# A change to a kernel

A Trainium2 kernel in Tile. Each change is traced through the code before it is run; then its result is given, and at the end why.

## The inputs

From the reference program:

~~~python
D_MODEL = 1024
BATCH = 1
SEQ = 1024
DEPTH = 1
DEC_BATCH = 8
DEC_SEQ = 1
PAST_LEN = 8192
PAGE_SIZE = 128
GLA_HEADS = 4
GLA_DK = D_MODEL // 2 // GLA_HEADS
GLA_DV = D_MODEL // GLA_HEADS
GLA_KEY_WIDTH = GLA_HEADS * GLA_DK
GLA_VAL_WIDTH = GLA_HEADS * GLA_DV
GATE_RANK = 16
GATE_TAU = 16.0
CHUNK = 64
POOL_WINDOWS = (2, 4, 8, 16)
POOL_GROUPS = 4
POOL_WIDTH = D_MODEL
POOL_GROUP_DIM = POOL_WIDTH // POOL_GROUPS
POOL_HIST = max(POOL_WINDOWS) - 1
N_MEM = 256
XA_HEADS = 4
XA_HEAD_DIM = D_MODEL // XA_HEADS
XA_WIDTH = XA_HEADS * XA_HEAD_DIM
N_BRANCH = 3
BRANCH_WIDTH = D_MODEL
EPS = 1e-6
SPLITS = (GLA_KEY_WIDTH, GLA_KEY_WIDTH, GLA_VAL_WIDTH, GLA_VAL_WIDTH, GATE_RANK,
          POOL_WIDTH, POOL_WIDTH, XA_WIDTH, XA_WIDTH, N_BRANCH * D_MODEL)
N_IN = sum(SPLITS)
kernel_name = 'gla_pool_xattn_hybrid_step'
_drawn_inputs = setup_inputs
def setup_inputs(seed: int = 0) -> dict:
    key = jax.random.key(seed)
    ks = jax.random.split(key, 24)
    f32 = jnp.float32
    nrm = lambda kk, shape, scale: jax.random.normal(kk, shape, f32) * scale
    return {
        'x_prompt': nrm(ks[0], (BATCH, SEQ, D_MODEL), 1.0),
        'x_sample': nrm(ks[1], (DEC_BATCH, DEC_SEQ, D_MODEL), 1.0),
        'mem_prompt': nrm(ks[2], (BATCH, N_MEM, D_MODEL), 1.0),
        'cache_mem_k': nrm(ks[3], (DEPTH, DEC_BATCH, N_MEM, XA_HEADS, XA_HEAD_DIM), 1.0),
        'cache_mem_v': nrm(ks[4], (DEPTH, DEC_BATCH, N_MEM, XA_HEADS, XA_HEAD_DIM), 1.0),
        'state_gla': nrm(ks[5], (DEPTH, DEC_BATCH, GLA_HEADS, GLA_DK, GLA_DV), 1.0),
        'state_pool': nrm(ks[6], (DEPTH, DEC_BATCH, POOL_HIST, POOL_WIDTH), 1.0),
        'w_in': nrm(ks[7], (DEPTH, D_MODEL, N_IN), D_MODEL ** -0.5),
        'w_a2': nrm(ks[8], (DEPTH, GATE_RANK, GLA_KEY_WIDTH), GATE_RANK ** -0.5),
        'b_a': nrm(ks[9], (DEPTH, GLA_KEY_WIDTH), 0.1),
        'gla_gain': 1.0 + nrm(ks[10], (DEPTH, GLA_VAL_WIDTH), 0.1),
        'pool_w': nrm(ks[11], (DEPTH, POOL_GROUPS, POOL_GROUP_DIM, POOL_GROUP_DIM), POOL_GROUP_DIM ** -0.5),
        'pool_scale': 1.0 + nrm(ks[12], (DEPTH, POOL_WIDTH), 0.1),
        'w_mk': nrm(ks[13], (DEPTH, D_MODEL, XA_WIDTH), D_MODEL ** -0.5),
        'w_mv': nrm(ks[14], (DEPTH, D_MODEL, XA_WIDTH), D_MODEL ** -0.5),
        'w_branch': nrm(ks[15], (DEPTH, N_BRANCH, BRANCH_WIDTH, D_MODEL), BRANCH_WIDTH ** -0.5),
        'w_out': nrm(ks[16], (DEPTH, D_MODEL, D_MODEL), D_MODEL ** -0.5),
        'norm_gain': 1.0 + nrm(ks[17], (DEPTH, D_MODEL), 0.1),
        'final_gain': 1.0 + nrm(ks[18], (D_MODEL,), 0.1),
    }
def setup_inputs(seed=0):
    import zlib
    import numpy as np
    out = dict(_drawn_inputs(seed))
    spreads = {}
    factors = {}
    for name, (base, spread) in spreads.items():
        noise = np.random.default_rng([zlib.crc32(name.encode()), seed]).standard_normal(out[name].shape)
        drawn = base * np.exp(spread * noise) if base else spread * noise
        out[name] = __import__('jax').numpy.asarray(drawn.astype(out[name].dtype))
    for name, factor in factors.items():
        out[name] = (out[name] * factor).astype(out[name].dtype)
    return out
~~~

## The kernel

This version passes the check below. Parts that the changes do not touch are left out, as marked.

~~~python
import math
from contextlib import ExitStack
import concourse.bass as bass
import concourse.tile as tile
from concourse import mybir
from concourse.masks import make_identity
from concourse._compat import with_exitstack
F32 = mybir.dt.float32
F32R = mybir.dt.float32r
I32 = mybir.dt.int32
U8 = mybir.dt.uint8
BF16 = mybir.dt.bfloat16
AF = mybir.ActivationFunctionType
ALU = mybir.AluOpType
AX = mybir.AxisListType
P = 128
D = 1024
T = 1024
NS = 8
TT = T + NS
NK = D // P
NH = 4
DK = 128
DV = 256
NM = 256
EPS = 1e-6
TAU = 16.0
CH = ((0, 384), (384, 384), (768, 264))
HT = TT // 2
QT = HT // 2
CT = 256
GATE = 16
NE = 30
NR = 11
WORK_A, WORK_B = 500.0, 100.0
WINDOWS = (2, 4, 8, 16)
HIST = 15
O_Q, O_K, O_V, O_G, O_A, O_U, O_PG, O_XQ, O_XG, O_M = (
    0, 512, 1024, 2048, 3072, 3088, 4112, 5136, 6160, 7184)
EW = 1032
EXP_LN_SET = 6
@with_exitstack
def trunk_kernel(ctx: ExitStack, tc: tile.TileContext,
                 x_p, x_s, mem, ck, cv, st_gla, st_pool, w_in, w_a2, b_a, gla_gain,
                 pool_w, pool_scale, w_mk, w_mv, w_branch, w_out, norm_gain, final_gain,
                 y_p, y_s, o_mk, o_mv, o_gla_p, o_pool_p, o_gla_s, o_pool_s):
    nc = tc.nc
    x_p, x_s, mem = x_p[0], x_s[:, 0, :], mem[0]
    ck, cv, st_gla, st_pool = ck[0], cv[0], st_gla[0], st_pool[0]
    w_in, w_a2, b_a, gla_gain = w_in[0], w_a2[0], b_a[0], gla_gain[0]
    pool_w, pool_scale, w_mk, w_mv = pool_w[0], pool_scale[0], w_mk[0], w_mv[0]
    w_branch, w_out, norm_gain = w_branch[0], w_out[0], norm_gain[0]
    y_p, y_s = y_p[0], y_s[:, 0, :]
    o_mk, o_mv = (o[0, 0].rearrange("m h d -> m (h d)") for o in (o_mk, o_mv))
    o_gla_p, o_pool_p, o_gla_s, o_pool_s = o_gla_p[0, 0], o_pool_p[0, 0], o_gla_s[0], o_pool_s[0]
    nosync = mybir.DependencyInfo(mybir.DependencyClass.NoSync, mybir.DependencyReason.DATA)
    table = {"load": None, "others": [], "exps": [], "new": []}
    def exp_ln_table():
        load = nc.scalar.add_instruction(mybir.InstLoadActFuncSet(
            act_func_set_id=EXP_LN_SET, name=nc.get_next_instruction_name(), engine=nc.scalar.engine,
            ins=[], outs=[]))
        for i in table["others"]:
            tc.add_manual_dep(load.ins, i.ins.name, nosync, reason="table set")
        table["load"], table["others"] = load, []
    def act(out, x, func, **kw):
        i = nc.scalar.activation(out, x, func, **kw)
        if func in (AF.Sigmoid, AF.Silu):
            table["others"].append(i)
            for e in table["exps"]:
                tc.add_manual_dep(i.ins, e.ins.name, nosync, reason="table set")
        else:
            tc.add_manual_dep(i.ins, table["load"].ins.name, nosync, reason="table set")
            table["new"].append(i)
        return i
    def other_table():
        table["exps"], table["new"] = table["new"], []
    exp_ln_table()
    cp = ctx.enter_context(tc.tile_pool(name="cp", bufs=1))
    dr = ctx.enter_context(tc.tile_pool(name="dr", bufs=1, space=bass.MemoryType.DRAM))
    ep = ctx.enter_context(tc.tile_pool(name="ep", bufs=NE))
    wk = ctx.enter_context(tc.tile_pool(name="wk", bufs=1))
    ps = ctx.enter_context(tc.tile_pool(name="ps", bufs=1, space=bass.MemoryType.PSUM))
    ctx.enter_context(tc.manual_schedule(engines={nc.tensor.engine, nc.sync.engine}))
    def PX():
        return ps.tile([P, 512], F32, tag="px", name="px", bufs=6)
    def PZ():
        return ps.tile([P, 512], F32, tag="pz", name="pz", bufs=2)
    def shaped(t, shape):
        n = math.prod(shape)
        t = t[:, :n]
        if len(shape) == 2:
            t = t.rearrange("p (a b) -> p a b", a=shape[0])
        elif len(shape) == 3:
            t = t.rearrange("p (a b c) -> p a b c", a=shape[0], b=shape[1])
        return t
    def E(shape, dt=F32, name="e"):
        return shaped(ep.tile([P, EW], dt, tag="e", name=name), shape)
    def R(shape, dt=F32, name="r"):
        return shaped(wk.tile([P, 512], dt, tag="ring", name=name, bufs=NR), shape)
    def V(shape, dt=F32, name="v"):
        return shaped(wk.tile([P, 512], dt, tag="own", name=name, bufs=4), shape)
    def RAW(name):
        return wk.tile([P, 4, CT], F32, tag="raw", name=name, bufs=3)
    def W2(name, dt=F32R):
        return wk.tile([P, 4, P], dt, tag="w2", name=name, bufs=10)
    def Q(name):
        return wk.tile([P, QT], F32, tag="q", name=name, bufs=5)
    def tiny(w, name="t", bufs=8):
        return wk.tile([P, 16], F32, tag="t", name=name, bufs=bufs)[:, :w]
    ident = cp.tile([P, P], F32, name="ident")
    make_identity(nc, ident)
    nmask = cp.tile([P, P], U8, name="nmask")
    mkf = R([P], name="mkf")
    nc.gpsimd.memset(mkf, 1.0)
    nc.gpsimd.affine_select(out=mkf, in_=mkf, compare_op=ALU.is_ge, fill=0.0,
                            base=-1, pattern=[[-1, P]], channel_multiplier=1)
    nc.vector.tensor_copy(nmask, mkf)
    zeros = cp.tile([P, P], F32, name="zeros")
    nc.gpsimd.memset(zeros, 0.0)
    smask = cp.tile([P, CT], BF16, name="smask")
    nc.gpsimd.memset(smask, 1.0)
    nc.gpsimd.memset(smask.rearrange("p (c t) -> p c t", t=64)[:, :, 0:1], 0.0)
    epst = cp.tile([P, 4], F32, name="epst")
# ... lines 124 to 126 left out
    vec = cp.tile([P, 32], F32, name="vec")
    rows = R([P], name="rows")
    nc.vector.memset(rows, 0.0)
    for n, src in ((0, norm_gain), (8, gla_gain), (16, pool_scale), (24, b_a)):
        nc.scalar.dma_start(out=rows[n:n + src.shape[0] // P], in_=src.rearrange("(k p) -> k p", p=P))
    def vectors():
        t = PZ()
        nc.tensor.transpose(t[:, :32], rows[:32], ident[:32, :32])
        nc.vector.tensor_copy(vec, t[:, :32])
    ngain, ggain, pscale, bav = vec[:, 0:8], vec[:, 8:16], vec[:, 16:24], vec[:, 24:28]
    rc = cp.tile([P, 4, 16], F32, name="rc")
# ... lines 138 to 144 left out
    sel = cp.tile([P, 4, NS], F32, name="sel")
# ... lines 146 to 151 left out
    pm = cp.tile([P, 2, NS, 32], F32, name="pm")
    nc.vector.memset(pm, 0.0)
    qm = pm[:, 0]
    w2 = cp.tile([P, 512], F32, name="w2")
    nc.vector.memset(w2, 0.0)
    ssq = cp.tile([P, 16], F32, name="ssq")
    nc.vector.memset(ssq, 1.0)
    smp = cp.tile([P, 33 * NS], F32, name="smp")
    brs = [cp.tile([P, NK, NS], F32, name=f"brs{n}") for n in range(3)]
    als = cp.tile([P, NS], F32, name="als")
    S_XQ, S_Q, S_K, S_V, S_U = 0, 8, 12, 16, 24
    def smp_of(j, n=1):
        return smp[:, NS * j:NS * (j + n)].rearrange("p (a b) -> p a b", a=n)
    def scratch(n, name, shape):
        return [dr.tile(list(shape), F32, name=f"{name}{i}") for i in range(n)]
    PAIR = (P, 4, HT)
    xq_scr, v_scr = scratch(NH, "xqs", (NS, 256)), scratch(NH, "vs", (NS, 256))
    acc_scr = [scratch(NK, f"acc{n}_", (P, TT)) for n in range(2)]
    mkv_scr = [scratch(NH, f"mkvs{o}", (P, 2, DV)) for o in range(2)]
    al_scr = scratch(2, "als", (P, HT))
    q_scr, k_scr, v_scr4 = (scratch(n, s, PAIR) for n, s in ((2, "qsc"), (2, "ksc"), (4, "vsc")))
    u_scr, xq_raw = (scratch(4, s, PAIR) for s in ("usc", "xqsc"))
    mix_scr = [scratch(4, f"mixsc{n}_", (P, 2, T)) for n in range(3)]
    m_scr = [scratch(4, f"msc{n}_", PAIR) for n in range(3)]
    br_scr = [scratch(4, f"brsc{n}_", PAIR) for n in range(3)]
    last = {}
    def split(dst_hi, dst_lo, src, scale=None):
        if scale is None:
            last["hi"] = nc.scalar.activation(dst_hi, src, AF.Copy)
            last["lo"] = nc.vector.tensor_tensor(dst_lo, src, dst_hi.bitcast(F32), op=ALU.subtract)
        else:
            nc.scalar.activation(dst_hi, src, AF.Copy, scale=scale)
            nc.vector.scalar_tensor_tensor(dst_lo, src, scale, dst_hi.bitcast(F32), op0=ALU.mult, op1=ALU.subtract)
    def split_r(src, shape, name, scale=None):
        hi, lo = R(shape, F32R, name + "h"), R(shape, F32R, name + "l")
        split(hi, lo, src, scale)
        return hi, lo
    def mm3(out, lh, ll, rh, rl, start, stop, more=False):
        nc.tensor.matmul(out, lhsT=lh, rhs=rh, start=start, stop=False, skip_group_check=more)
        nc.tensor.matmul(out, lhsT=lh, rhs=rl, start=False, stop=False, skip_group_check=more)
        nc.tensor.matmul(out, lhsT=ll, rhs=rh, start=False, stop=stop, skip_group_check=more)
    def rstd_of(ssq, inv_n, parts=P):
        n = ssq.shape[-1]
        v = tiny(n, "rv")[:parts]
        r = tiny(n, "rr")[:parts]
        q = tiny(n, "rq")[:parts]
        nc.vector.tensor_scalar(v, ssq, inv_n, EPS, op0=ALU.mult, op1=ALU.add)
        act(r, v, AF.Ln)
        act(r, r, AF.Exp, scale=-0.5)
        nc.vector.tensor_tensor(q, r, r, op=ALU.mult)
        nc.vector.tensor_tensor(q, q, v, op=ALU.mult)
# ... lines 203 to 205 left out
    xs_t = E([D], name="xs")[:NS]
    nc.sync.dma_start(out=xs_t, in_=x_s)
    x_t, memx = [], []
    def load_x(tb):
        x_t.append(E([D], name=f"x{tb}"))
        nc.sync.dma_start(out=x_t[tb], in_=x_p[tb * P:(tb + 1) * P, :])
    for tb in range(4):
        load_x(tb)
    wa = R([NK, 32], name="wa")
    nc.vector.memset(wa, 0.0)
    def small_loads():
        nc.sync.dma_start(out=wa[:, :, :GATE], in_=w_in[:, O_A:O_A + GATE].rearrange("(k p) n -> p k n", p=P))
        for j in range(4):
            nc.sync.dma_start(out=w2[32 * j:32 * j + GATE], in_=w_a2)
    ORDER = (2, 0, 1)
    class Pair:
        def __init__(self, src, dst, s0=None, gated=None):
            self.src, self.dst, self.s0, self.gated = src, dst, s0, gated
        def load(self):
            self.raw = []
            for i in range(2):
                raw = RAW("raw")
                nc.sync.dma_start(out=raw, in_=self.src.rearrange("(k p) n -> p k n", p=P)[:, 4 * i:4 * i + 4])
                self.raw.append(raw)
        def operands(self):
            lo, hi = self.raw
            a11, a12, a21, a22 = lo[:, :, :P], hi[:, :, :P], lo[:, :, P:], hi[:, :, P:]
            def of(x, y, op):
                s = wk.tile([P, 4, P], F32, tag="ws", name="ws", bufs=3)
                nc.vector.tensor_tensor(s, x, y, op=op)
                return s
            def parts(src, name):
                h, l = W2(name + "h"), W2(name + "l")
                split(h, l, src)
                return h, l
            yield parts(a11, "a11")
            yield parts(a12, "a12")
            s1 = of(a21, a22, ALU.add)
            s2 = of(s1, a11, ALU.subtract)
            yield parts(s2, "s2")
            yield parts(s1, "s1")
            yield parts(of(a11, a21, ALU.subtract), "s3")
            yield parts(of(a12, s2, ALU.subtract), "s4")
            yield parts(a22, "a22")
    def cols_of(off):
        return w_in[:, off:off + 2 * P]
    pairs = []
    for off, dst, s0, n in ((O_XQ, xq_raw, S_XQ, 4), (O_Q, q_scr, S_Q, 2), (O_K, k_scr, S_K, 2),
                            (O_V, v_scr4, S_V, 4), (O_U, u_scr, S_U, 4)):
        pairs += [Pair(cols_of(off + 2 * P * j), dst[j], s0=s0 + 2 * j) for j in range(n)]
    for n in ORDER:
        pairs += [Pair(cols_of(O_M + n * D + 2 * P * j), m_scr[n][j]) for j in range(4)]
    for n, off in ((2, O_XG), (0, O_G), (1, O_PG)):
        pairs += [Pair(cols_of(off + 2 * P * j), br_scr[n][j], gated=(n, j)) for j in range(4)]
    NPAIR = len(pairs)
    seq = [(0, 0)]
    for i in range(NPAIR):
        seq += [(i, j) for j in range(1, 5)]
        if i + 1 < NPAIR:
            seq.append((i + 1, 0))
        seq += [(i, 5), (i, 6)]
    RIGHT = ("11", "21", "t2", "t1", "t3", "22", "t4")
    AHEAD = 4
    left, prep = {}, {"n": 0}
    def prepare(n):
        while prep["n"] < min(n + 1, len(seq)):
            i, j = seq[prep["n"]]
            p = pairs[i]
            if j == 0:
                p.gen = p.operands()
            left[i, j] = next(p.gen)
            if j == 2 and i + 1 < NPAIR:
                pairs[i + 1].load()
            prep["n"] += 1
    pairs[0].load()
    for tb in range(4, 8):
        load_x(tb)
    small_loads()
    for a in range(2):
        memx.append(E([D], name=f"memx{a}"))
        nc.sync.dma_start(out=memx[a], in_=mem[a * P:(a + 1) * P, :])
    memT = []
    def mem_transposed():
        for k2 in range(NK // 2):
            t = PZ()
            for j in range(2):
                for a in range(2):
                    k = 2 * k2 + j
                    nc.tensor.transpose(t[:, j * NM + a * P: j * NM + (a + 1) * P], memx[a][:, k * P:(k + 1) * P], ident)
            memT.append(R([2, NM], name="memT"))
            nc.vector.tensor_copy(memT[k2].rearrange("p j m -> p (j m)"), t)
    def mem_weights(n):
        h, o = divmod(n, 2)
        raw = [R([2, DV], name="wm") for _ in range(4)]
        for i in range(4):
            nc.sync.dma_start(out=raw[i], in_=(w_mk, w_mv)[o][i * 256:(i + 1) * 256, h * DV:(h + 1) * DV]
                              .rearrange("(k p) n -> p k n", p=P))
        return raw
    def mem_units():
        ahead = mem_weights(0)
        yield
        for n in range(2 * NH):
            h, o = divmod(n, 2)
            raw, ahead = ahead, mem_weights(n + 1) if n + 1 < 2 * NH else None
            for a in range(2):
                t = PZ()
                for k in range(NK):
                    nc.tensor.matmul(t[:, :DV], lhsT=memT[k // 2][:, k % 2, a * P:(a + 1) * P],
                                     rhs=raw[k // 2][:, k % 2], start=k == 0, stop=k == NK - 1)
                m = Q("mkv")[:, :DV]
                nc.scalar.activation(m, t[:, :DV], AF.Copy)
# ... lines 317 to 320 left out
    def norm_rows(ts, cols):
        for j, x in enumerate(ts):
            m = x.shape[0]
            jk = E([D], name="junk")
            nc.scalar.activation(jk[:m], x, AF.Square, accum_out=ssq[:m, cols + j:cols + j + 1])
        r = rstd_of(ssq[:, cols:cols + len(ts)], 1.0 / D)
        for j, x in enumerate(ts):
            m = x.shape[0]
            if j % 2:
                nc.scalar.activation(x, x, AF.Copy, scale=r[:m, j:j + 1])
            else:
                nc.vector.tensor_scalar(x, x, r[:m, j:j + 1], None, op0=ALU.mult)
    def half_transposed(i, h):
        xt = x_t[4 * i:4 * i + 4]
        for k in range(NK):
            if k % 2 == 0:
                h.append(E([2, HT], name=f"h{i}{k}"))
            t = PX()
            for j in range(4):
                nc.tensor.transpose(t[:, j * P:(j + 1) * P], xt[j][:, k * P:(k + 1) * P], ident)
            dst = h[k // 2][:, k % 2, :512]
            if k % 2:
                nc.scalar.activation(dst, t, AF.Copy, scale=ngain[:, k:k + 1])
            else:
                nc.vector.tensor_scalar(dst, t, ngain[:, k:k + 1], None, op0=ALU.mult)
    def sample_columns(ts, i, h):
        tv = ts.rearrange("p (k b) -> p k b", b=NS)
        for k2 in range(4):
            nc.vector.tensor_tensor(h[k2][:, :, 512:HT], tv[:, 2 * k2:2 * k2 + 2, 4 * i:4 * i + 4],
                                    ngain[:, 2 * k2:2 * k2 + 2, None].to_broadcast([P, 2, 4]), op=ALU.mult)
# ... lines 351 to 363 left out
    ops = {}
    def operand(name, k, src):
        hi, lo = (E([2, HT], F32R, name=f"o{name}{k}{j}") for j in range(2))
        split(hi, lo, src)
        ops.setdefault(name, []).append((hi, lo))
    def product(acc, n, start):
        i, j = seq[n]
        lh, ll = left[i, j]
        for c in range(2):
            for k in range(4):
                hi, lo = ops[RIGHT[j]][k // 2]
                rh, rl = (x[:, k % 2, c * QT:(c + 1) * QT] for x in (hi, lo))
                mm3(acc[c][:, :QT], lh[:, k, :], ll[:, k, :], rh, rl, start and k == 0, k == 3, not start)
            yield c
    def run_product(n):
        i, j = seq[n]
        p = pairs[i]
        def saved(acc, c, name):
            r = Q(name)
            nc.scalar.activation(r, acc[c][:, :QT], AF.Copy)
            return r
        def piece(t, h, c):
            return t[:, h, c * QT:(c + 1) * QT]
        def diagonal(x, e):
            if e == 0:
                return x[:, 0:16].rearrange("p (a b) -> p a b", b=4)[:, 0:4:3]
            return x[:, 4:12].rearrange("p (a b) -> p a b", b=4)
# ... lines 391 to 403 left out
        def gate(t, h):
            if p.gated:
                act(t[:, h], t[:, h], AF.Silu)
        def mixed(e):
            if p.gated:
                n, g = p.gated
                for i in range(2):
                    ch, hf = divmod((0, 3, 1, 2)[2 * e + i], 2)
                    p.mix[e].append(loaded(mix_scr[n][g][:, ch, 512 * hf:512 * hf + 512], [512], "mix"))
# ... lines 413 to 444 left out
        elif j == 5:
            p.e2 = E([2, HT], name="c2")
            mixed(1)
            for c in product(p.z, n, False):
# ... lines 449 to 451 left out
                yield
        else:
            for c in product(p.x, n, False):
                dst = piece(p.e2, 1, c)
                if p.gated:
                    act(dst, p.x[c][:, :QT], AF.Silu)
                else:
                    nc.scalar.activation(dst, p.x[c][:, :QT], AF.Copy)
                if c:
                    finish(p.e2, 1)
                yield
    def chunk_of(scr, c):
        return scr[:, c // 2:4:2, (c % 2) * CT:(c % 2 + 1) * CT]
    def mix_chunk(n, h, c):
        return mix_scr[n][h][:, :, c * CT:(c + 1) * CT]
    def loaded(src, shape, name, alloc=None):
        t = (alloc or R)(shape, name=name)
        nc.sync.dma_start(out=t, in_=src)
        return t
    def column0(t, d):
        return t.rearrange("p (i d j r) -> p i d j r", i=2, d=2, j=4)[:, :, d, :, 0]
    def perm8(ap):
        return ap.rearrange("p (i j) -> p i j", i=2)
    cross = {}
    def cross_load(h):
        cross["raw", h] = [loaded(mkv_scr[o][h], [2, DV], "mkv") for o in range(2)]
    def cross_memory(h):
        mk, mv = cross["raw", h]
        t = PZ()
        for i in range(2):
            for a in range(2):
                nc.tensor.transpose(t[:, i * NM + a * P:i * NM + (a + 1) * P], mk[:, a, i * P:(i + 1) * P], ident)
        cross["mk", h] = split_r(t.rearrange("p (i m) -> p i m", i=2), [2, NM], "mkT")
        cross["mv", h] = split_r(mv, [2, DV], "mvs")
    def cross_queries(h, c):
        raw = loaded(chunk_of(xq_raw[h], c), [2, CT], "xq")
        cross["q", h, c] = split_r(raw, [2, CT], "xqs", 1.0 / 16.0)
    def cross_scores(h, c):
        xh, xl = cross["q", h, c]
        mh, ml = cross["mk", h]
        t = PZ()
        for j in range(2):
            for i in range(2):
                cs = slice(j * P, (j + 1) * P)
                mm3(t[:, j * NM:(j + 1) * NM], xh[:, i, cs], xl[:, i, cs], mh[:, i], ml[:, i], i == 0, i == 1)
        nm = tiny(2, "nm")
        nc.vector.tensor_reduce(nm, t.rearrange("p (j m) -> p j m", j=2), axis=AX.X, op=ALU.max, negate=True)
        p = R([2, NM], name="p")
        sm = tiny(2, "sm")
        for j in range(2):
            act(p[:, j], t[:, j * NM:(j + 1) * NM], AF.Exp, bias=nm[:, j:j + 1], accum_out=sm[:, j:j + 1])
        nc.vector.reciprocal(sm, sm)
        for j in range(2):
            nc.vector.tensor_scalar(p[:, j], p[:, j], sm[:, j:j + 1], None, op0=ALU.mult)
        cross["p", h, c] = p
    def cross_weights(h, c):
        p = cross["p", h, c]
        t = PZ()
        for a in range(2):
            for j in range(2):
                nc.tensor.transpose(t[:, (2 * a + j) * P:(2 * a + j + 1) * P], p[:, j, a * P:(a + 1) * P], ident)
        cross["pT", h, c] = split_r(t.rearrange("p (a t) -> p a t", a=2), [2, CT], "pT")
    def cross_values(h, c):
        ph, pl_ = cross["pT", h, c]
        vh, vl = cross["mv", h]
        g = R([2, CT], name="xo")
        t = PZ()
        for i in range(2):
            cs = slice(i * P, (i + 1) * P)
            for a in range(2):
                mm3(t[:, i * CT:(i + 1) * CT], vh[:, a, cs], vl[:, a, cs], ph[:, a], pl_[:, a], a == 0, a == 1)
        nc.scalar.activation(g, t.rearrange("p (i t) -> p i t", i=2), AF.Copy)
        nc.gpsimd.dma_start(out=mix_chunk(2, h, c), in_=g)
    def cross_sample(h):
# ... lines 526 to 534 left out
        sc = wk.tile([P, 16], F32, tag="sc", name="sc", bufs=2)
# ... lines 536 to 565 left out
        def own_values(i):
            return [loaded(cv[4 * i + j, :, h, :].rearrange("(a p) d -> p a d", p=P), [2, DV], "vc", V) for j in range(4)]
        vc = own_values(0)
        yield 1.2
        yield 0.5
        cs = R([2, DV], name="cs")
        for i in range(2):
# ... lines 573 to 577 left out
            nc.scalar.activation(cs[:, i], t[:, :DV], AF.Copy)
            vc = own_values(1) if i == 0 else None
            yield 1.2
            yield 0.5
# ... lines 582 to 589 left out
    def cross_steps():
        def scores(n):
            cross_scores(n // 4, n % 4)
        def memory(n):
            if n % 4 == 0:
                cross_memory(n // 4)
        def weights(n):
            cross_weights(n // 4, n % 4)
        def values(n):
            cross_values(n // 4, n % 4)
        samples = chain_of(cross_sample(h) for h in range(NH))
        cross_load(0)
        cross_memory(0)
        yield 2
        cross_queries(0, 0)
        for s in range(16 + 2):
            if s < 16:
                scores(s)
                yield 3
                if s + 1 < 16:
                    cross_queries((s + 1) // 4, (s + 1) % 4)
            if s % 4 == 3 and s < 15:
                cross_load(s // 4 + 1)
            if s >= 1:
                yield next(samples, 0)
            if 0 <= s - 2:
                values(s - 2)
                yield 1.7
            if s % 4 == 3 and s < 15:
                memory(s + 1)
                yield 2
# ... lines 621 to 623 left out
            for _ in range(3):
                if s >= 1:
                    yield next(samples, 0)
        yield from samples
    def chain_of(gens):
        for g in gens:
            yield from g
    gla = {}
    def gate_exps(t, w, h, z, m):
        nc.scalar.activation(z, t, AF.Abs, bias=bav[:, h:h + 1])
        nc.vector.tensor_scalar(m, t, bav[:, h:h + 1], 0.0, op0=ALU.add, op1=ALU.min)
        act(z, z, AF.Exp, scale=-1.0)
        act(z, z, AF.Ln, bias=one_c)
        nc.vector.tensor_tensor(m, m, z, op=ALU.subtract)
    def gla_load(h, c):
        alc = wk.tile([P, CT], F32, tag="alc", name="alc", bufs=2)
        nc.sync.dma_start(out=alc, in_=al_scr[c // 2][:, (c % 2) * CT:(c % 2 + 1) * CT])
        kq = R([2, CT], name="kq")
        for j, scr in enumerate((k_scr, q_scr)):
            nc.sync.dma_start(out=kq[:, j], in_=scr[h // 2][:, 2 * (h % 2) + c // 2, (c % 2) * CT:(c % 2 + 1) * CT])
        gla["in", h, c] = alc, kq
    def gla_gates(h, c):
# ... lines 646 to 653 left out
        dec = wk.tile([P, 4], F32, tag="dec", name="dec", bufs=3)
        d2 = dec.rearrange("p (c e) -> p c e", e=2)
        act(d2, bl, AF.Exp, scale=1.0 / TAU)
        decp = wk.tile([P, 2], F32, tag="decp", name="decp", bufs=3)
        nc.vector.tensor_tensor(decp, d2[:, :, 0], d2[:, :, 1], op=ALU.mult)
        blp = wk.tile([P, 4], F32, tag="blp", name="blp", bufs=2)
# ... lines 660 to 665 left out
        act(z, b, AF.Exp, scale=1.0 / TAU, bias=lnq_c)
# ... lines 667 to 670 left out
        act(z, b, AF.Exp, scale=-1.0 / TAU)
# ... lines 672 to 674 left out
        act(z, z, AF.Exp, scale=1.0 / TAU)
# ... lines 676 to 690 left out
    def gla_recur(h, pr):
        c, cs = pr // 2, slice((pr % 2) * P, (pr % 2 + 1) * P)
        hi, lo = gla["w", h, pr]
# ... lines 694 to 701 left out
        s2 = wk.tile([P, DV], F32, tag="st", name="st", bufs=2)
# ... lines 703 to 709 left out
        if pr % 2 == 0:
            sq = wk.tile([P, 2], F32, tag="sq", name="sq", bufs=3)
            gla["o", h, c] = R([2, DV], name="on"), sq
        on, sq = gla["o", h, c]
        nc.scalar.activation(on[:, pr % 2], to, AF.Copy)
        nc.scalar.activation(to, to, AF.Square, accum_out=sq[:, pr % 2:pr % 2 + 1])
        if pr % 2:
            r = rstd_of(sq, 1.0 / DV)
            for j in range(2):
                nc.scalar.activation(on[:, j], on[:, j], AF.Copy, scale=r[:, j:j + 1])
    def gla_values(h, c):
        gla["v", h, c] = loaded(chunk_of(v_scr4[h], c), [2, CT], "v")
    def gla_out(h, c):
        on, _ = gla["o", h, c]
        g = R([2, CT], name="go")
        t = PZ()
        for i in range(2):
            for j in range(2):
                nc.tensor.transpose(t[:, i * CT + j * P:i * CT + (j + 1) * P], on[:, j, i * P:(i + 1) * P], ident)
        for i in range(2):
            nc.scalar.activation(g[:, i], t[:, i * CT:(i + 1) * CT], AF.Copy, scale=ggain[:, 2 * h + i:2 * h + i + 1])
        nc.gpsimd.dma_start(out=mix_chunk(0, h, c), in_=g)
    def gla_sample(h):
# ... lines 733 to 739 left out
        t = PZ()
        nc.tensor.matmul(t[:, :NS], lhsT=w2[:, h * P:(h + 1) * P], rhs=als, start=True, stop=True)
        z, m = tiny(NS, "gz"), tiny(NS, "gm")
        gate_exps(t[:, :NS], NS, h, z, m)
        dec = wk.tile([P, NS], F32, tag="as", name="as", bufs=2)
        act(dec, m, AF.Exp, scale=1.0 / TAU)
        nc.vector.tensor_scalar(qm[:, :, 0], smp_of(S_Q + h)[:, 0], DK ** -0.5, None, op0=ALU.mult)
        yield 2
        ks = smp_of(S_K + h)[:, 0]
        def states(b0):
            s0 = loaded(st_gla[b0:b0 + 2, h].rearrange("b k v -> k b v"), [2, DV], "s0", V)
            vb = V([2, DV], name="vb")
            nc.gpsimd.dma_start(out=vb, in_=v_scr[h][b0:b0 + 2].partition_broadcast(P))
            for i in range(2):
                b = b0 + i
                nc.scalar.activation(s0[:, i], s0[:, i], AF.Copy, scale=dec[:, b:b + 1])
                nc.vector.scalar_tensor_tensor(s0[:, i], vb[:, i], ks[:, b:b + 1], s0[:, i], op0=ALU.mult, op1=ALU.add)
            nc.gpsimd.dma_start(out=o_gla_s[b0:b0 + 2, h].rearrange("b k v -> k b v"), in_=s0)
            return s0
        os_ = R([2, DV], name="os")
        sq = wk.tile([P, 2], F32, tag="sqs", name="sqs", bufs=2)
        for i in range(2):
            s0 = []
            for b0 in (0, 2):
                s0.append(states(4 * i + b0))
                yield 2
            yield 0.5
            t = PZ()
            for j in range(4):
                nc.tensor.matmul(t[32 * j:32 * j + 32, :DV], lhsT=qm[:, 4 * i + j, :], rhs=s0[j // 2][:, j % 2, :],
                                 start=True, stop=True)
            nc.scalar.activation(os_[:, i], t[:, :DV], AF.Copy)
            nc.scalar.activation(t[:, :DV], t[:, :DV], AF.Square, accum_out=sq[:, i:i + 1])
            yield 1
        r = rstd_of(sq, 1.0 / DV)
        for i in range(2):
            nc.scalar.activation(os_[:, i], os_[:, i], AF.Copy, scale=r[:, i:i + 1])
        yield 1
        yield 0.5
# ... lines 779 to 782 left out
        for d in range(2):
            nc.vector.tensor_scalar(perm8(brs[0][:, 2 * h + d]), column0(t, d), ggain[:, 2 * h + d:2 * h + d + 1], None,
                                    op0=ALU.mult)
        yield 1.2
    def gla_steps():
        samples = chain_of(gla_sample(h) for h in range(NH))
        N = 16
        gla_load(0, 0)
        gla_load(0, 1)
        gla_gates(0, 0)
        gla_values(0, 0)
        yield 5
        for n in range(N + 1):
            h, c = divmod(n, 4)
            ph, pc = divmod(n - 1, 4)
            if n + 1 < N:
                gla_gates(*divmod(n + 1, 4))
                yield 5
            if n < N:
                gla_within(h, 2 * c)
                yield 2
            if n > 0:
                gla_recur(ph, 2 * pc + 1)
                yield 2
            if n < N:
                gla_within(h, 2 * c + 1)
                yield 2
                if n + 2 < N:
                    gla_load(*divmod(n + 2, 4))
                if n + 1 < N:
                    gla_values(*divmod(n + 1, 4))
                gla_recur(h, 2 * c)
                yield 2
            if n > 0:
                gla_out(ph, pc)
                yield 2
            if n >= 2:
                for _ in range(2):
                    yield next(samples, 0)
        yield from samples
    HALO = 16
    def pool_steps():
        for g, w in enumerate(WINDOWS):
            raw = loaded(pool_w[g].rearrange("(k p) n -> p k n", p=P), [2, DV], "pwr")
            pw = split_r(raw, [2, DV], "pw")
            hist = R([DV], name="hist")
            nc.sync.dma_start(out=hist[:NS * HIST], in_=st_pool.rearrange("b j c -> (b j) c")[:, g * DV:(g + 1) * DV])
            us = smp_of(S_U + 2 * g, 2)
            t = PZ()
            for i in range(2):
                nc.tensor.matmul(t[:, i * NS:(i + 1) * NS], lhsT=hist[:NS * HIST, i * P:(i + 1) * P],
                                 rhs=sel[:NS * HIST, g, :], start=True, stop=True)
            for i in range(2):
                nc.tensor.transpose(t[:NS, (1 + i) * P:(2 + i) * P], us[:, i], ident)
            f = tiny(16, "f8").rearrange("p (i b) -> p i b", i=2)
            ds = wk.tile([P, 2, NS], F32, tag="ds", name="ds", bufs=2)
            nc.vector.tensor_tensor(f, t[:, :2 * NS].rearrange("p (i b) -> p i b", i=2), us, op=ALU.add)
            nc.vector.scalar_tensor_tensor(ds, f, 1.0 / w, us, op0=ALU.mult, op1=ALU.subtract)
            hr = R([DV], name="hr")
            nc.scalar.activation(hr[:NS], t[:NS, P:3 * P], AF.Copy)
            nc.gpsimd.dma_start(out=o_pool_s[:, HIST - 1, g * DV:(g + 1) * DV], in_=hr[:NS])
            yield 3
            diffs, us_ = {}, {}
            def rows(c):
                c0 = (c % 2) * CT
                for i in range(2):
                    u = R([HALO + CT], name="u")
                    row = 2 * i + c // 2
                    if c == 0:
                        nc.gpsimd.memset(u[:, :HALO], 0.0)
                    elif c == 2:
                        nc.sync.dma_start(out=u[:, :HALO], in_=u_scr[g][:, row - 1, 512 - HALO:512])
                    if c % 2:
                        nc.sync.dma_start(out=u, in_=u_scr[g][:, row, c0 - HALO:c0 + CT])
                    else:
                        nc.sync.dma_start(out=u[:, HALO:], in_=u_scr[g][:, row, c0:c0 + CT])
                    us_[c, i] = u
            def windows(c):
                n = HALO + CT
                diff = R([2, CT], name="df")
                for i in range(2):
                    u = us_[c, i]
                    s, step = u, 1
                    while step < w:
                        s2 = R([n], name="sw")
                        lo = 2 * step - 1
                        nc.vector.tensor_tensor(s2[:, lo:n], s[:, lo:n], s[:, lo - step:n - step], op=ALU.add)
                        s, step = s2, 2 * step
                    u0 = 0
                    if c == 0:
                        u0 = 16
                        f = tiny(16, "f")
                        nc.vector.tensor_tensor(f, s[:, HALO:HALO + 16], rc[:, g, :], op=ALU.mult)
                        nc.vector.tensor_tensor(diff[:, i, :16], f, u[:, HALO:HALO + 16], op=ALU.subtract)
                    nc.vector.scalar_tensor_tensor(diff[:, i, u0:], s[:, HALO + u0:], 1.0 / w, u[:, HALO + u0:],
                                                   op0=ALU.mult, op1=ALU.subtract)
                diffs[c] = split_r(diff, [2, CT], "df")
            def mixed(c):
                dh, dl = diffs[c]
                gt = R([2, CT], name="po")
                t = PZ()
                for i in range(2):
                    cs = slice(i * P, (i + 1) * P)
                    for k in range(2):
                        mm3(t[:, i * CT:(i + 1) * CT], pw[0][:, k, cs], pw[1][:, k, cs], dh[:, k], dl[:, k], k == 0, k == 1)
                for i in range(2):
                    nc.scalar.activation(gt[:, i], t[:, i * CT:(i + 1) * CT], AF.Copy, scale=pscale[:, 2 * g + i:2 * g + i + 1])
                nc.gpsimd.dma_start(out=mix_chunk(1, g, c), in_=gt)
            rows(0)
# ... lines 892 to 894 left out
            for i in range(2):
                for k in range(2):
                    nc.tensor.matmul(t[:, i * NS:(i + 1) * NS], lhsT=raw[:, k, i * P:(i + 1) * P], rhs=ds[:, k],
                                     start=k == 0, stop=k == 1)
            for i in range(2):
                nc.vector.tensor_scalar(brs[1][:, 2 * g + i], t[:, i * NS:(i + 1) * NS],
                                        pscale[:, 2 * g + i:2 * g + i + 1], None, op0=ALU.mult)
            yield 3 + g
            for c in range(4):
# ... lines 904 to 907 left out
                mixed(c)
                yield 4 + g if c < 3 else 2
            t = PZ()
            for i in range(2):
                nc.tensor.transpose(t[:HIST, i * P:(i + 1) * P], us_[3, i][:, HALO + CT - HIST:HALO + CT], ident)
            hr = R([DV], name="hp")
            nc.scalar.activation(hr[:HIST], t[:HIST, :DV], AF.Copy)
            nc.gpsimd.dma_start(out=o_pool_p[:, g * DV:(g + 1) * DV], in_=hr[:HIST])
            yield 1
    mem = mem_units()
    def mix():
        yield from cross_steps()
        yield from gla_steps()
    class Stream:
        def __init__(self, steps, work, first, last):
            self.steps, self.work, self.first, self.last, self.done = steps, work, first, last, 0
        def run(self, slot):
            while self.done < self.work * (slot - self.first) / (self.last - self.first):
                cost = next(self.steps, None)
                if cost is None:
                    break
                self.done += cost
        def rest(self):
            self.done += sum(self.steps)
            assert abs(self.done - self.work) < 9, self.done
    streams = [Stream(mix(), WORK_A, 14 * 2, int(14 * 25.5)), Stream(pool_steps(), WORK_B, int(14 * 25.5), 14 * 36 - 6)]
    state = {"slot": 0}
    def fill():
        s = state["slot"] = state["slot"] + 1
        if s % 2 == 0:
            next(mem, None)
        for stream in streams:
            stream.run(s)
    def emit(n, ahead=AHEAD):
        prepare(n + ahead)
        if seq[n] == (28, 0):
            streams[0].rest()
            other_table()
        elif seq[n] == (36, 0):
            streams[1].rest()
        for _ in run_product(n):
            fill()
    vectors()
    norm_rows(x_t[:4] + [xs_t], 0)
    half_transposed(0, hA)
    ts = PZ()
    for k in range(NK):
        nc.tensor.transpose(ts[:, k * NS:(k + 1) * NS], xs_t[:, k * P:(k + 1) * P], ident[:NS, :NS])
    tss = brs[0].rearrange("p k b -> p (k b)")
    nc.vector.tensor_copy(tss, ts[:, :64])
    sample_columns(tss, 0, hA)
    for k in range(2):
        operand("11", k, hA[k])
    gate_half(0, hA)
    with tc.issue_after(last["hi"].ins), tc.issue_after(last["lo"].ins):
        prepare(0)
        norm_rows(x_t[4:], 8)
    emit(0, 0)
    mem_transposed()
    nc.gpsimd.dma_start(out=o_pool_s[:, 0:HIST - 1, :], in_=st_pool[:, 1:HIST, :])
    prepare(1)
    half_transposed(1, hB)
# ... lines 970 to 972 left out
    gate_half(1, hB)
    next(mem)
    next(mem)
    t2 = []
    for k in range(2):
        nc.vector.tensor_tensor(hA[k], hB[k], hA[k], op=ALU.subtract)
        t2.append(E([2, HT], name="t2"))
        nc.vector.tensor_tensor(t2[k], hB[k + 2], hA[k], op=ALU.subtract)
        operand("t2", k, t2[k])
    emit(1)
    next(mem)
    for k in range(2):
        operand("t1", k, hA[k])
# ... lines 986 to 1000 left out
    def branch_k(n, k):
        hi, lo = E([2, HT], F32R, name=f"bh{n}"), E([2, HT], F32R, name=f"bl{n}")
        for hf in range(2):
            row = br_scr[n][k // 2][:, 2 * (k % 2) + hf]
            raw = loaded(row[:, :512], [512], "brr")
            split(hi[:, hf, :512], lo[:, hf, :512], raw)
        nc.sync.dma_start(out=brs[n][:, k].rearrange("p (h b) -> p h b", h=2),
                          in_=br_scr[n][k // 2][:, 2 * (k % 2):2 * (k % 2) + 2, 512:HT])
        split(hi[:, :, 512:HT], lo[:, :, 512:HT], brs[n][:, k].rearrange("p (h b) -> p h b", h=2))
        return hi.rearrange("p h t -> p (h t)"), lo.rearrange("p h t -> p (h t)")
    units = [(o, n, d) for o, n in enumerate(ORDER) for d in range(NK)]
    inputs = {}
    def fetch(u):
        o, n, d = units[u]
        raw = RAW("wbr").rearrange("p a b -> p (a b)").rearrange("p (k n) -> p k n", k=NK)
        nc.sync.dma_start(out=raw, in_=w_branch[n][:, d * P:(d + 1) * P].rearrange("(k p) n -> p k n", p=P))
        w = []
        for i in range(2):
            h, l = W2("wbh"), W2("wbl")
            split(h, l, raw[:, 4 * i:4 * i + 4])
            w.append((h, l))
        sig = E([TT], name="sig")
        nc.sync.dma_start(out=sig.rearrange("p (h t) -> p h t", h=2), in_=m_scr[n][d // 2][:, 2 * (d % 2):2 * (d % 2) + 2])
        act(sig, sig, AF.Sigmoid)
        acc = None
        if o > 0:
            acc = E([TT], name="acc")
            nc.sync.dma_start(out=acc, in_=acc_scr[o - 1][d])
        inputs[u] = w, sig, acc
    mg, late = [None] * NK, []
    mgs = [cp.tile([P, NK, NS], F32R, name=f"mgs{i}") for i in range(2)]
    def mg_split(d, s):
        hi, lo = E([TT], F32R, name=f"mg{d}h"), E([TT], F32R, name=f"mg{d}l")
        split(hi, lo, s)
        mg[d] = hi, lo
        for x, y in zip((hi, lo), mgs):
            nc.gpsimd.tensor_copy(y[:, d].rearrange("p (h b) -> p h b", h=2),
                                  x.bitcast(F32).rearrange("p (h t) -> p h t", h=2)[:, :, 512:HT])
    wo = {}
    def w_out_unit(k, hf):
        raw = loaded(w_out[k * P:(k + 1) * P, 512 * hf:512 * hf + 512], [512], "wor", V)
        if hf:
            e = E([2, 512], F32R, name="woe")
            hi, lo = e[:, 0], e[:, 1]
        elif k < 3:
            hi, lo = (W2("wo").rearrange("p a b -> p (a b)") for _ in range(2))
        else:
            hi, lo = R([512], F32R, "woh"), R([512], F32R, "wol")
        split(hi, lo, raw)
        wo[k, hf] = hi, lo
# ... lines 1051 to 1089 left out
        def tokens(k, i):
            c0 = (tb // 4) * HT + (tb % 4) * P
            return mg[k][i][:, c0:c0 + P] if tb < 8 else mgs[i][:, k]
# ... lines 1093 to 1095 left out
        parts = [(0, 512, 512), (512, 1024, 256 if tb == order[-1] else 512)]
# ... lines 1097 to 1110 left out
        dst = y_p[tb * P:(tb + 1) * P] if tb < 8 else y_s
# ... lines 1112 to 1115 left out
_INS = ['x_prompt', 'x_sample', 'mem_prompt', 'cache_mem_k', 'cache_mem_v', 'state_gla', 'state_pool',
        'w_in', 'w_a2', 'b_a', 'gla_gain', 'pool_w', 'pool_scale', 'w_mk', 'w_mv', 'w_branch', 'w_out',
        'norm_gain', 'final_gain']
_OUTS = [((1, 1024, 1024), 'float32'), ((8, 1, 1024), 'float32'),
# ... lines 1120 to 1122 left out
def kernel(**inputs):
# ... lines 1124 to 1130 left out
    for name in _INS:
        a = _np.ascontiguousarray(inputs[name])
        arrays[f"in_{name}_dram"] = a
        args.append(nc.dram_tensor(f"in_{name}_dram", a.shape, _mybir.dt.from_np(a.dtype), kind="ExternalInput").ap())
    for i, (shape, dtype) in enumerate(_OUTS):
        dt = _mybir.dt.from_np(_np.dtype(dtype))
        args.append(nc.dram_tensor(f"out_{i}_dram", shape, dt, kind="ExternalOutput").ap())
# ... lines 1138 to 1142 left out
~~~

## The check

Each version is built for the chip and then run in the instruction-level simulator with its race detector on. The run must end, and the outputs must be finite and agree with the reference within bounds. A version can fail by a data race, a semaphore race, a deadlock, NaN or inf, wrong values, a read of memory that it has not written, or a refusal by the build. The simulator fills memory that was never written with NaN and refuses most reads of bytes that still belong to an earlier tile. Tile gives a tile its slot at its first write; tiles of one tag take their slots in the order in which the code first writes them, while other ready work may be reordered; a deadlock over slots is found when the kernel is built. The race detector takes semaphore waits and drains, with what follows from them, as order. Queue order serves between TensorE's matmuls and transposes, except in the row-tile case below; on another engine it does not order a compute instruction's write after an earlier compute instruction's read, whatever the distance. It also counts as data races, when nothing orders them, two engines on one PSUM bank and 32-partition quadrant, reads included; two matmuls from different row tiles of one tiling mode into one bank and quadrant; and two Pool instructions in which different Q7 cores both read or both write the same 16 partitions, the cores being counted from each operand's start partition. A wait on an engine's compute instruction covers its earlier compute instructions. Most reads of SBUF or PSUM bytes last written under another tensor's name are refused, padding included.

## Change 1, to the kernel above

~~~diff
--- before.py
+++ after.py
@@ -32,7 +32,7 @@
 GATE = 16
 NE = 30
 NR = 11
-WORK_A, WORK_B = 500.0, 100.0
+WORK_A, WORK_B = 503.0, 100.0
 WINDOWS = (2, 4, 8, 16)
 HIST = 15
 O_Q, O_K, O_V, O_G, O_A, O_U, O_PG, O_XQ, O_XG, O_M = (
@@ -186,6 +186,10 @@
         hi, lo = R(shape, F32R, name + "h"), R(shape, F32R, name + "l")
         split(hi, lo, src, scale)
         return hi, lo
+    def split_in(x, shape, name, scale=None):
+        hi, lo = R(shape, F32R, name + "h"), x.bitcast(F32R)
+        split(hi, lo, x, scale)
+        return hi, lo
     def mm3(out, lh, ll, rh, rl, start, stop, more=False):
         nc.tensor.matmul(out, lhsT=lh, rhs=rh, start=start, stop=False, skip_group_check=more)
         nc.tensor.matmul(out, lhsT=lh, rhs=rl, start=False, stop=False, skip_group_check=more)
@@ -220,13 +224,11 @@
     ORDER = (2, 0, 1)
     class Pair:
         def __init__(self, src, dst, s0=None, gated=None):
-            self.src, self.dst, self.s0, self.gated = src, dst, s0, gated
-        def load(self):
-            self.raw = []
-            for i in range(2):
-                raw = RAW("raw")
-                nc.sync.dma_start(out=raw, in_=self.src.rearrange("(k p) n -> p k n", p=P)[:, 4 * i:4 * i + 4])
-                self.raw.append(raw)
+            self.src, self.dst, self.s0, self.gated, self.raw = src, dst, s0, gated, [None, None]
+        def load(self, i):
+            raw = RAW("raw")
+            nc.sync.dma_start(out=raw, in_=self.src.rearrange("(k p) n -> p k n", p=P)[:, 4 * i:4 * i + 4])
+            self.raw[i] = raw
         def operands(self):
             lo, hi = self.raw
             a11, a12, a21, a22 = lo[:, :, :P], hi[:, :, :P], lo[:, :, P:], hi[:, :, P:]
@@ -274,10 +276,15 @@
             if j == 0:
                 p.gen = p.operands()
             left[i, j] = next(p.gen)
-            if j == 2 and i + 1 < NPAIR:
-                pairs[i + 1].load()
+            if (i, j) == (0, 1):
+                pairs[1].load(0)
+            if j == 4 and i + 1 < NPAIR:
+                pairs[i + 1].load(1)
+            elif j == 6 and i + 2 < NPAIR:
+                pairs[i + 2].load(0)
             prep["n"] += 1
-    pairs[0].load()
+    for i in range(2):
+        pairs[0].load(i)
     for tb in range(4, 8):
         load_x(tb)
     small_loads()
@@ -482,10 +489,11 @@
             for a in range(2):
                 nc.tensor.transpose(t[:, i * NM + a * P:i * NM + (a + 1) * P], mk[:, a, i * P:(i + 1) * P], ident)
         cross["mk", h] = split_r(t.rearrange("p (i m) -> p i m", i=2), [2, NM], "mkT")
-        cross["mv", h] = split_r(mv, [2, DV], "mvs")
+        cross["mv", h] = split_in(mv, [2, DV], "mvs")
+    def cross_fetch(h, c):
+        cross["xq", h, c] = loaded(chunk_of(xq_raw[h], c), [2, CT], "xq")
     def cross_queries(h, c):
-        raw = loaded(chunk_of(xq_raw[h], c), [2, CT], "xq")
-        cross["q", h, c] = split_r(raw, [2, CT], "xqs", 1.0 / 16.0)
+        cross["q", h, c] = split_in(cross["xq", h, c], [2, CT], "xqs", 1.0 / 16.0)
     def cross_scores(h, c):
         xh, xl = cross["q", h, c]
         mh, ml = cross["mk", h]
@@ -600,15 +608,19 @@
         samples = chain_of(cross_sample(h) for h in range(NH))
         cross_load(0)
         cross_memory(0)
+        cross_fetch(0, 0)
         yield 2
         cross_queries(0, 0)
+        cross_fetch(0, 1)
         for s in range(16 + 2):
             if s < 16:
                 scores(s)
                 yield 3
                 if s + 1 < 16:
-                    cross_queries((s + 1) // 4, (s + 1) % 4)
-            if s % 4 == 3 and s < 15:
+                    cross_queries(*divmod(s + 1, 4))
+                if s + 2 < 16:
+                    cross_fetch(*divmod(s + 2, 4))
+            if s % 4 == 2 and s < 14:
                 cross_load(s // 4 + 1)
             if s >= 1:
                 yield next(samples, 0)
@@ -746,10 +758,12 @@
         nc.vector.tensor_scalar(qm[:, :, 0], smp_of(S_Q + h)[:, 0], DK ** -0.5, None, op0=ALU.mult)
         yield 2
         ks = smp_of(S_K + h)[:, 0]
-        def states(b0):
+        def fetch(b0):
             s0 = loaded(st_gla[b0:b0 + 2, h].rearrange("b k v -> k b v"), [2, DV], "s0", V)
             vb = V([2, DV], name="vb")
             nc.gpsimd.dma_start(out=vb, in_=v_scr[h][b0:b0 + 2].partition_broadcast(P))
+            return s0, vb
+        def states(b0, s0, vb):
             for i in range(2):
                 b = b0 + i
                 nc.scalar.activation(s0[:, i], s0[:, i], AF.Copy, scale=dec[:, b:b + 1])
@@ -759,10 +773,13 @@
         os_ = R([2, DV], name="os")
         sq = wk.tile([P, 2], F32, tag="sqs", name="sqs", bufs=2)
         for i in range(2):
+            fetched = [fetch(4 * i + b0) for b0 in (0, 2)]
+            yield 1
+            yield 0.5
             s0 = []
             for b0 in (0, 2):
-                s0.append(states(4 * i + b0))
-                yield 2
+                s0.append(states(4 * i + b0, *fetched[b0 // 2]))
+                yield 1.5
             yield 0.5
             t = PZ()
             for j in range(4):
@@ -822,11 +839,16 @@
         yield from samples
     HALO = 16
     def pool_steps():
+        def group_fetch(g):
+            raw = loaded(pool_w[g].rearrange("(k p) n -> p k n", p=P), [2, DV], "pwr", V)
+            hist = V([DV], name="hist")
+            nc.sync.dma_start(out=hist[:NS * HIST], in_=st_pool.rearrange("b j c -> (b j) c")[:, g * DV:(g + 1) * DV])
+            return raw, hist
+        fetched = group_fetch(0)
         for g, w in enumerate(WINDOWS):
-            raw = loaded(pool_w[g].rearrange("(k p) n -> p k n", p=P), [2, DV], "pwr")
+            raw, hist = fetched
             pw = split_r(raw, [2, DV], "pw")
-            hist = R([DV], name="hist")
-            nc.sync.dma_start(out=hist[:NS * HIST], in_=st_pool.rearrange("b j c -> (b j) c")[:, g * DV:(g + 1) * DV])
+            fetched = group_fetch(g + 1) if g < 3 else None
             us = smp_of(S_U + 2 * g, 2)
             t = PZ()
             for i in range(2):
@@ -876,7 +898,7 @@
                         nc.vector.tensor_tensor(diff[:, i, :16], f, u[:, HALO:HALO + 16], op=ALU.subtract)
                     nc.vector.scalar_tensor_tensor(diff[:, i, u0:], s[:, HALO + u0:], 1.0 / w, u[:, HALO + u0:],
                                                    op0=ALU.mult, op1=ALU.subtract)
-                diffs[c] = split_r(diff, [2, CT], "df")
+                diffs[c] = split_in(diff, [2, CT], "df")
             def mixed(c):
                 dh, dl = diffs[c]
                 gt = R([2, CT], name="po")
@@ -920,11 +942,12 @@
         yield from gla_steps()
     class Stream:
         def __init__(self, steps, work, first, last):
-            self.steps, self.work, self.first, self.last, self.done = steps, work, first, last, 0
+            self.steps, self.work, self.first, self.last, self.done, self.over = steps, work, first, last, 0, False
         def run(self, slot):
             while self.done < self.work * (slot - self.first) / (self.last - self.first):
                 cost = next(self.steps, None)
                 if cost is None:
+                    self.over = True
                     break
                 self.done += cost
         def rest(self):
@@ -933,11 +956,11 @@
     streams = [Stream(mix(), WORK_A, 14 * 2, int(14 * 25.5)), Stream(pool_steps(), WORK_B, int(14 * 25.5), 14 * 36 - 6)]
     state = {"slot": 0}
     def fill():
-        s = state["slot"] = state["slot"] + 1
-        if s % 2 == 0:
-            next(mem, None)
-        for stream in streams:
-            stream.run(s)
+        s = state["slot"] = state["slot"] + 2
+        next(mem, None)
+        streams[0].run(s)
+        if streams[0].over:
+            streams[1].run(s)
     def emit(n, ahead=AHEAD):
         prepare(n + ahead)
         if seq[n] == (28, 0):
@@ -946,7 +969,8 @@
         elif seq[n] == (36, 0):
             streams[1].rest()
         for _ in run_product(n):
-            fill()
+            pass
+        fill()
     vectors()
     norm_rows(x_t[:4] + [xs_t], 0)
     half_transposed(0, hA)
~~~

### Trace

1. Hunks in order.
 - `WORK_A` goes 500 to 503.
 - `split_in`: ring tile for hi, lo written in place over the source through `x.bitcast(F32R)`.
 - `Pair.load(i)`: one half per call, tag "raw" (3 slots).
 - `prepare`: half loads at (0,1), j==4 and j==6.
 - `cross_memory`, `cross_queries`: `split_in`; new `cross_fetch` holds an xq ring tile.
 - `cross_steps`: xq fetched one chunk ahead; `cross_load` moves from s%4==3 to s%4==2.
 - `gla_sample`: `fetch` split from `states`, tag "own" (4 slots), new yields.
 - `pool_steps`: weights and history move from ring to "own", one group ahead; diff uses `split_in`.
 - `Stream.over`, `fill`, `emit`: one fill per product, slot +2, pool after `over`.

2. Does the work assert still hold? Old `gla_sample` yields per i: 2+2+0.5+1 = 5.5. New: 1+0.5+1.5+1.5+0.5+1 = 6. Two i and four heads add 4, against +3 in `WORK_A`, so `abs(self.done - self.work) < 9` shifts by 1. Part of the sum is in left-out lines and cannot be formed.

3. Is `split_in` legal in place? ACT writes hi from x. DVE then computes x − hi (or x·scale − hi) onto x, same addresses, same tile name. The DVE op needs hi, so it follows the ACT read. Neither DVE form has a two-port mode with two tensor inputs (the Trainium skill gives `tensor_tensor` only 1× and 2×_1P), so split-half reading does not arise. The lo output is typed F32R before the matmul. Whether the builder objects to an earlier fp32 DMA into that tile is not stated by the Trainium skill.

4. RAW slots. Pair 0 takes two, and (0,1) loads half 0 of pair 1 into the third. `lo` of pair 0 is last read at j=4 (a11−a21); then `pairs[1].load(1)`. `hi` is last read at j=6; then `pairs[2].load(0)`. Middle, i=10: half 1 of pair 11 at (10,4), before (11,0) unpacks `lo, hi = self.raw`; its half 0 came at (9,6). Last: `i + 2 < NPAIR` and `i + 1 < NPAIR` stop it. Never more than three are live.

5. Are DRAM scratches written before the earlier fetches? Pair i ends at product 7(i+1). Stream A starts above slot 28, at product 14, when xq heads 0 and 1 are stored. Head 2 ends at product 21 (slot 44), about 24 units of work into the stream; its fetch is at s=6, beyond at least six 3-unit score steps plus the 1.7-unit values and the weights and samples. Head 3 has a wider margin.

6. "own" tag. `gla_sample` takes s0, vb, s0, vb = 4; the next i's fetch follows the matmuls and stores of the previous one in code. Pool: raw and hist of g plus g+1 = 4, and g+2 is fetched only after all uses of g. Pool begins only after `self.over = True`, so the gla V tiles are past their last use. A `run` finds None once the threshold exceeds done, within a few slots of 357.

7. Ring, 11 slots: does cross still fit? The `weights` helper's only possible call is in the left-out end of the loop body (621 to 623). For `values(s - 2)` to find its pT, the latest placing is weights(s−1) at the end of iteration s, and an earlier placing holds more. Take that one, counting no sample tile. Iteration s=2 after `scores(2)`: mkT 2, mv 2, pT(0) 2, p(1), p(2) = 8. `cross_queries(3)` adds hi, its xq is live: 10. `cross_fetch` of chunk 4: 11. Then `cross_load(1)` wants 2 more: 13. In the old code at s=3, mkT was already free: mv 2, pT 2, p 2, q 2 = 8, plus mkv 2 = 10.

8. Does that wait resolve? The SP queue stalls at the mkv loads. PE goes on to `values(0)`, whose matmuls free pT(0): 9, then mkv: 11. Tile "xo" is the twelfth and waits, holding its PZ bank. `weights(1)` transposes use the second PZ slot and free p(1); xo is written and stored, and its slot returns. Then 10 are live; pT hi is 11th and pT lo waits, holding a PZ. Only `scores(3)` frees q and mkT, and it has one PZ left. With no sample tile anywhere this resolves.

9. Now one sample ring tile, such as `cs = R([2, DV], name="cs")`, live there. After pT(0) goes: mkT 2, mv 2, q 2, xq 1, p 2, cs 1 = 10; mk is 11th, mv waits. `values(0)` holds one PZ, since xo comes behind mv in tag order. `weights(1)` holds the other and frees p(1), which mv takes: 11. xo has no slot, pT hi is behind xo, and both `PZ` slots (bufs=2) are held. `scores(3)`, sample transposes, `cross_memory` and `weights(2)` all need a PZ. Nothing can release a ring slot: a cycle.

10. Can a sample tile fall in such a window? `cross_sample` steps run four per iteration from s=1, and cs lives across at least the four yields of its loop, about an iteration. Its exact placing depends on the left-out lines 526 to 565 and 582 to 589. Other windows are tight too. At the end of s=3: mv 2, new mkT 2, new mv 2, q 2, xq 1, p 1 = 10, plus pT 2 = 12 (old: 11). If cs is first written behind the waiting pT lo, its PSUM tile keeps the last PZ, and `scores(4)` cannot start.

11. cs first written in the s=4 step after `scores(4)`: live 10 with pT(2), then p(4) makes 11 and the hi of queries(5) waits. The sample matmul takes a PZ and `values(2)` the other, freeing pT(2): hi and xq(6) refill to 11. cs and xo both wait, holding both PZ slots, and `weights(3)` cannot start. This is again a cycle, so several placings of cs close it.

12. Pool ring: raw, hist and one diff part leave the ring, so demand falls. Gla ring tiles are unchanged apart from the longer life of `os_`.

13. Weighing: no race, stale read or wrong index was found. The ring gains one steady tile (the xq ahead) and two more at s%4==2, against 11 slots that were nearly full, with two PZ slots coupling the waits. The likeliest first failure is a slot deadlock at build; a pass needs the hidden sample tiles to miss these windows.

Verdict before the run: it deadlocks (chance of passing: 37 in 100).

### Result

The version deadlocked.

~~~text
DeadlockException: Deadlock detected!
Tile s4h_2245 (needed by I-2247, InstActivation from kernel.py::180) is waiting for a slot of tag 'w2' of pool 'wk' (bufs=10); all of that tag's slots are held by a11h_2200, a11l_2201, a12h_1967, a12l_1968, s1h_2084, s1l_2085, s2h_2016, s2l_2017, s3h_2141, s3l_2142.
Tile pz_2191 (needed by I-2192, InstMatmult from kernel.py::520) is waiting for a slot of tag 'pz' (without tag= or offset=, a tile's tag is its name) of pool 'ps' (bufs=2); all of that tag's slots are held by pz_2121, pz_2176.
Tile cs_2120 (needed by I-2130, InstActivation from kernel.py::586) is waiting for a slot of tag 'ring' of pool 'wk' (bufs=11); all of that tag's slots are held by mkTh_1960, mkTl_1961, mkv_1374, mkv_1730, mvsh_1385, mvsh_1964, p_1885, p_2077, xq_1927, xq_2118, xqsh_2115.
Tile raw_2303 (needed by I-2304, InstDMACopy from kernel.py::230) is waiting for a slot of tag 'raw' (without tag= or offset=, a tile's tag is its name) of pool 'wk' (bufs=3); all of that tag's slots are held by raw_1748, raw_1896, raw_2145.
Tile ws_2539 (needed by I-2540, InstTensorTensor from kernel.py::237) is waiting for a slot of tag 'ws' (without tag= or offset=, a tile's tag is its name) of pool 'wk' (bufs=3); all of that tag's slots are held by ws_2243, ws_2412, ws_2414.
If the tiles on a line above must be live at the same time, raise bufs= for their tag or give some of them another tag.
  line 1162, in kernel: with _tile.TileContext(nc) as tc:
~~~

## Trying a fix

Step 11 found this cycle. `xq_2118` takes ring slot 11, so `cs_2120` waits and keeps `pz_2121`; `pz_2176` is the other PZ, held for `values(2)`, whose xo waits behind cs. `pz_2191` is the transpose tile of `weights(3)`. The w2, raw and ws lines are likely consequences. Steps 7 to 9 give the similar `cross_load` window, mended too.

~~~diff
--- before.py
+++ after.py
@@ -612,15 +612,14 @@
         yield 2
         cross_queries(0, 0)
-        cross_fetch(0, 1)
         for s in range(16 + 2):
             if s < 16:
+                if s + 1 < 16:
+                    cross_fetch(*divmod(s + 1, 4))
                 scores(s)
+                if s % 4 == 3 and s < 15:
+                    cross_load(s // 4 + 1)
                 yield 3
                 if s + 1 < 16:
                     cross_queries(*divmod(s + 1, 4))
-                if s + 2 < 16:
-                    cross_fetch(*divmod(s + 2, 4))
-            if s % 4 == 2 and s < 14:
-                cross_load(s // 4 + 1)
             if s >= 1:
                 yield next(samples, 0)
~~~

The fetch stays ahead of its scores step, but is no longer live across the sample, value and weight tiles. After `cross_queries` the ring holds what the passing kernel held: two q tiles and no extra xq. The mkv pair now follows `scores(3)`, whose matmuls release both mkT tiles. No space and no yield total changes. The risk is another fault in the hidden sample lines, the gla or pool fetches, or the work sum. Chance of passing: 77 in 100.

The patched version was refused by the build.

~~~text
DOES NOT COMPILE: [INTERNAL_ERROR] [NCC_INLA001] Unhandled exception with message: === BIR verification failed ===
Reason: Instruction output is consumed by FP32r matmult I-10500 but is not rounded to FP32r
Instruction: I-10398
Opcode: TensorScalarPtr
Instruction Source: (TensorScalarPtr: I-10398)Source Kernel "kernel:"File "kernel.py",line 898
Output index: 0
Argument AP:
Access Pattern: [[512,128],[1,240]]
Offset: 16
Memory Location: {df_10392}@SB<0,163424>(128x2048)#Internal DebugInfo: <df_10392||[128, 512]>
[cut]
~~~

### A second try, on top of the first

The first fault is gone: the slots no longer close a cycle, and a build rule that it hid now shows. I-10398 writes `df_10392` in fp32, 240 columns from offset 16. That is the `scalar_tensor_tensor` of `windows(0)` onto `diff[:, i, u0:]` with `u0 = 16`. `split_in(diff, [2, CT], "df")` then makes the same bytes lo, and the matmul I-10500 in `mixed` reads them as FP32r. The later subtraction rounds them, but the build still ties the earlier fp32 writer to that matmul. The message is cut after this instruction. The `tensor_tensor` onto `diff[:, i, :16]` makes the same slip. The lo part needs a tile with no fp32 compute writer, which `split_r` supplies; an F32R diff would lose low bits before the split. The other two `split_in` sources, mv and xq, are written only by DMA before the split, and the printed part names neither.

~~~diff
--- before.py
+++ after.py
@@ -898,5 +898,5 @@
                     nc.vector.scalar_tensor_tensor(diff[:, i, u0:], s[:, HALO + u0:], 1.0 / w, u[:, HALO + u0:],
                                                    op0=ALU.mult, op1=ALU.subtract)
-                diffs[c] = split_in(diff, [2, CT], "df")
+                diffs[c] = split_r(diff, [2, CT], "df")
             def mixed(c):
                 dh, dl = diffs[c]
~~~

Both fp32 writes of diff then end in a tile that no matmul reads, and hi and lo are written as F32R. The pool again needs one more ring tile for a moment, as in the passing kernel, while raw and hist stay in "own", so its ring demand is no higher than before. The risk is that the cut message hid the same refusal for mv or xq, whose fp32 writers are DMAs, or a race or stale read seen only in the simulator. Chance of passing: 77 in 100.

The patched version passed the check.

The pass confirms that the two moved loads and `split_r` for diff suffice together; neither move ran alone, and the patched version was not run on a chip. It cures both faults for the check and adds no waits for order's sake. Given up are the longer lead of the xq and mkv loads and the in-place diff split. Naming `values(2)` and `weights(3)` rested on the left-out lines 621 to 623.

## Why change 1 failed

The rule of the first fault comes from the message and from the code's slot counts: a ring tile fetched ahead holds one of `NR = 11` slots from its first write. A tile that waits for the ring keeps its PZ, of which there are two. Before the change the fetch of an xq chunk came after the scores of the chunk before it, just ahead of its own split, so no unsplit xq was held through the sample, value and weight steps.

The second rule comes from the build: the output of an arithmetic instruction, such as this `scalar_tensor_tensor`, that an FP32r matmul consumes must be rounded to FP32r. Writing lo over a tile through `x.bitcast(F32R)` leaves the tile's earlier fp32 compute writes tied to the matmul. Before the change `split_r` gave diff a separate lo tile.

On a chip. The build stops while the instructions are being ordered, so no program exists and nothing reaches a chip.

The trace in hindsight. Step 11 decided it. The message confirms its count and its two held PZ slots almost tile by tile.

Steps 9 and 10 describe other windows, at s=2 and before `scores(4)`; no run failed in them. Steps 7 to 11 rested on a guess about where `weights` and `cs` fall, since those lines are left out; the message bears the guess out for s=4.

Step 3 doubted only an earlier fp32 DMA into the tile, and for mv and xq the build does not object: the patched version passes while it keeps `split_in` for these two, which only DMAs from the DRAM scratches write before the split. The step missed the case of diff, which compute instructions write in fp32 and for which the build refused the in-place split. Its remark that lo is typed F32R before the matmul is true but does not cover those earlier writers, and step 13 looked for no such refusal.

The patched version keeps 11 ring slots. It fetches xq just before the scores step that precedes its split, and mkv after `scores(3)`, so the extra tiles of steps 7 and 10 are not there.

To carry over. When a change fetches a tile one step ahead in a nearly full tag, count that tag at each step, including tiles from interleaved generators. Then check whether a tile waiting there holds a PSUM slot that the releasing instruction needs. When a change writes an F32R part over its fp32 source, check which instructions wrote that source.
